# A change to a kernel

A Trainium2 kernel in raw Bass. Each change is traced through the code before it is run; then its result is given, and at the end why.

## The inputs

From the reference program:

~~~python
D_MODEL = 2048
BATCH = 1
SEQ = 256
DEPTH = 1
MIX_W = D_MODEL
GROUP_W = MIX_W // 4
HEAD_DIM = 64
CONV_A_CH = GROUP_W
CONV_A_K = 3
SWA_HEADS = GROUP_W // HEAD_DIM
SWA_KV_HEADS = 2
SWA_WINDOW = 128
SSM_D_INNER = GROUP_W
SSM_HEADDIM = 64
SSM_HEADS = SSM_D_INNER // SSM_HEADDIM
SSM_GROUPS = 2
SSM_STATE = 128
SSM_CONV_K = 4
SSM_CHUNK = 128
SSM_XBC = SSM_D_INNER + 2 * SSM_GROUPS * SSM_STATE
SB_HEADS = GROUP_W // HEAD_DIM
Q_BLOCK = 128
N_EXPERTS = 16
N_EXPERT_GROUPS = 4
EXPERTS_PER_GROUP = N_EXPERTS // N_EXPERT_GROUPS
TOPK_GROUPS = 1
TOP_K = 2
D_FF = 1024
MOE_BLOCK = 128
N_MOD = 6
EPS = 1e-6
IN_A = 3 * CONV_A_CH
IN_B = SWA_HEADS * HEAD_DIM + 2 * SWA_KV_HEADS * HEAD_DIM
IN_C = SSM_D_INNER + SSM_XBC + SSM_HEADS
IN_D = 3 * SB_HEADS * HEAD_DIM
IN_DIM = IN_A + IN_B + IN_C + IN_D
kernel_name = "hybrid_parallel_groups_adaln_moe"
_drawn_inputs = setup_inputs
def setup_inputs(seed: int = 0) -> dict:
    key = jax.random.key(seed)
    ks = jax.random.split(key, 32)
    f32 = jnp.float32
    L, D = DEPTH, D_MODEL
    def nrm(k, shape, scale):
        return jax.random.normal(k, shape, f32) * scale
    dt0 = jnp.exp(jax.random.uniform(ks[14], (L, SSM_HEADS), f32, math.log(1e-3), math.log(1e-1)))
    return {
        "x": nrm(ks[0], (BATCH, SEQ, D), 1.0),
        "c": nrm(ks[1], (BATCH, D), 1.0),
        "w_mod": nrm(ks[2], (L, D, N_MOD * D), 0.5 * D ** -0.5),
        "b_mod": nrm(ks[3], (L, N_MOD * D), 0.01),
        "norm1_g": 1.0 + nrm(ks[4], (L, D), 0.02),
        "norm2_g": 1.0 + nrm(ks[5], (L, D), 0.02),
        "w_in": nrm(ks[6], (L, D, IN_DIM), D ** -0.5),
        "w_out": nrm(ks[7], (L, MIX_W, D), MIX_W ** -0.5),
        "conv_a_w": nrm(ks[8], (L, CONV_A_K, CONV_A_CH), CONV_A_K ** -0.5),
        "gn_a": 1.0 + nrm(ks[9], (L, GROUP_W), 0.02),
        "attn_sinks": nrm(ks[10], (L, SWA_HEADS), 1.0),
        "gn_b": 1.0 + nrm(ks[11], (L, GROUP_W), 0.02),
        "ssm_conv_w": nrm(ks[12], (L, SSM_CONV_K, SSM_XBC), SSM_CONV_K ** -0.5),
        "ssm_conv_b": nrm(ks[13], (L, SSM_XBC), 0.01),
        "dt_bias": dt0 + jnp.log(-jnp.expm1(-dt0)),
        "a_log": jnp.log(jax.random.uniform(ks[15], (L, SSM_HEADS), f32, 1.0, 16.0)),
        "d_skip": 1.0 + nrm(ks[16], (L, SSM_HEADS), 0.1),
        "ssm_norm_g": 1.0 + nrm(ks[17], (L, SSM_D_INNER), 0.02),
        "gn_d": 1.0 + nrm(ks[18], (L, GROUP_W), 0.02),
        "router_w": nrm(ks[19], (D, N_EXPERTS), D ** -0.5),
        "router_bias": nrm(ks[20], (N_EXPERTS,), 0.01),
        "moe_w_gate": nrm(ks[21], (L, N_EXPERTS, D, D_FF), D ** -0.5),
        "moe_w_up": nrm(ks[22], (L, N_EXPERTS, D, D_FF), D ** -0.5),
        "moe_w_down": nrm(ks[23], (L, N_EXPERTS, D_FF, D), D_FF ** -0.5),
        "final_g": 1.0 + nrm(ks[24], (D,), 0.02),
    }
def setup_inputs(seed=0):
    import zlib
    import numpy as np
    out = dict(_drawn_inputs(seed))
    spreads = {}
    factors = {'gn_a': 35.52,
     'gn_b': 41.034,
     'ssm_conv_b': 4.682,
     'ssm_norm_g': 43.319,
     'gn_d': 33.188,
     'final_g': 8.312,
     'norm2_g': 4.732}
    for name, (base, spread) in spreads.items():
        noise = np.random.default_rng([zlib.crc32(name.encode()), seed]).standard_normal(out[name].shape)
        drawn = base * np.exp(spread * noise) if base else spread * noise
        out[name] = __import__('jax').numpy.asarray(drawn.astype(out[name].dtype))
    for name, factor in factors.items():
        out[name] = (out[name] * factor).astype(out[name].dtype)
    return out
~~~

## The kernel

This version passes the check below. Parts that the changes do not touch are left out, as marked.

~~~python
from contextlib import ExitStack
import numpy as np
import concourse.bass as bass
from concourse import mybir
F32 = mybir.dt.float32
I32 = mybir.dt.int32
ALU = mybir.AluOpType
ACT = mybir.ActivationFunctionType
AX = mybir.AxisListType.X
D = 2048
SEQ = 256
P = 128
NT = SEQ // P
KT = D // P
GW = 512
NE = 16
FF = 1024
EXPERT = D * FF
EPS = 1e-6
SLOT = 4096
NSLOT = 6
NSLOT_B = 4
# ... lines 23 to 26 left out
A_B, A_C, A_X = 0, 512, 1024
B_Q, B_KV = 1536, 2048
C_Z, C_XS, C_BC, C_DT = 2304, 2816, 3328, 3840
D_Q, D_K, D_V = 3848, 4360, 4872
# ... lines 31 to 56 stand in the diff
          ssm_conv_w, ssm_conv_b, dt_bias, a_log, d_skip, ssm_norm_g, gn_d, router_w, router_bias,
          moe_w_gate, moe_w_up, moe_w_down, final_g, out):
    ctx = ExitStack()
    with ctx:
        mem = ctx.enter_context(nc.sbuf_tensor("mem", [P, 53120], F32))
        itab = ctx.enter_context(nc.sbuf_tensor("itab", [1, 64], I32))
        ps = ctx.enter_context(nc.psum_tensor("ps", [P, 4096], F32))
        def at(start, *shape):
            n = int(np.prod(shape))
            a = mem[:, start:start + n]
            if len(shape) == 2:
                a = a.rearrange("p (a b) -> p a b", b=shape[1])
            elif len(shape) == 3:
                a = a.rearrange("p (a b c) -> p a b c", b=shape[1], c=shape[2])
            return a
        def bank(b, n=1):
            return ps[:, 512 * b:512 * (b + n)]
        H1 = NSLOT * SLOT
        ACC_A, ACC_B = H1 + 4096, H1 + 8192
        REST = H1 + 12288
        X1, YT, XG, CONST = REST, REST + 4096, REST + 8192, REST + 8192 + 6144
# ... lines 78 to 84 stand in the diff
        ab, ac, au = at(X1, 4, SEQ), at(X1 + 1024, 4, SEQ), at(X1 + 2048, 4, SEQ + 2)
        kdup = at(X1 + 3088, 2, SEQ)
        xraw = at(XG, 8, SEQ + 3)
        zg = at(XG, 4, SEQ)
        xc = at(XG + 2072, 8, SEQ)
# ... lines 90 to 95 stand in the diff
        seg = at(WC + 1024, 8, P)
        cum_e = at(WC + 2048, 8, P)
        cbm = at(WC + 3072, 2, P)
# ... lines 99 to 105 left out
        x1 = xtok
        xacc = at(YT, NT, D)
        xaT = h1T
        xg = [at(XG + 3072 * u, KT, 192) for u in range(2)]
        y_sb = at(H1, D)
# ... lines 111 to 114 left out
        def route(*shape):
            a = at(rt[0], *shape)
            rt[0] += int(np.prod(shape))
            return a
        probs, sel, chosen, second, gates, pos, posq = (route(NT, NE) for _ in range(7))
        gsc, gmask, q4, g8b, r1 = route(NT, 4), route(NT, 4), route(7, 8), route(8), route(NT)
        wdesc, cnt, cntq, ovr, ovc, ovx, shift_l = (route(NE) for _ in range(7))
# ... lines 122 to 141 left out
        ident, ones = small(P), small(P)
# ... lines 143 to 147 left out
        cols = small(P)
        rw = small(KT, NE)
        wdt = small(KT, 8)
        dtb, alog, sink, rbias, dsk8, dsk = small(8), small(8), small(8), small(NE), small(8), small(4)
        cond, mod1, a1 = small(16), small(32), small(16)
        sh2, a2 = small(16), small(16)
        ss, rs, rs2, rs3, eps = small(2), small(2), small(2), small(2), small(1)
# ... lines 155 to 160 left out
        c_c, c_n1, c_ca, c_cw, c_cb = 0, 16, 32, 44, 76
        c_gn = [84, 88, 92, 96]
        c_n2 = 100
        NPAR = 116
        sems = {}
        def ev(name):
            if name not in sems:
                sems[name] = ctx.enter_context(nc.semaphore(name))
            return sems[name]
        ITEMS = stream()
        where = {it: n for n, it in enumerate(ITEMS)}
        NITEMS = len(ITEMS)
# ... lines 173 to 187 stand in the diff
        def loop_sems(tag):
            return {n: ev(f"{tag}_{n}") for n in (
                "slot_used", "onehot_ready", "gathered", "xg_ready", "pg_transposed", "pg_ready", "silu_done",
                "hid_ready", "hid_transposed", "xg_scaled", "squared", "hidT_act", "hidT_dve", "y_ready", "combined", "added_lo", "added_hi")}
# ... lines 192 to 194 left out
        def _(sp):
            sp.dma_start(mem[0:16, XG:XG + P], c.rearrange("b (k p) -> (b k) p", p=P)).then_inc(ev("params_in"), 16)
            sp.dma_start(mem[16:32, XG:XG + P], norm1_g.rearrange("b (k p) -> (b k) p", p=P)).then_inc(ev("params_in"), 16)
            sp.dma_start(mem[32:44, XG:XG + P], conv_a_w.rearrange("b w (k p) -> (b w k) p", p=P)).then_inc(ev("params_in"), 16)
            sp.dma_start(mem[44:76, XG:XG + P], ssm_conv_w.rearrange("b w (k p) -> (b w k) p", p=P)).then_inc(ev("params_in"), 16)
            sp.dma_start(mem[76:84, XG:XG + P], ssm_conv_b.rearrange("b (k p) -> (b k) p", p=P)).then_inc(ev("params_in"), 16)
# ... lines 201 to 206 stand in the diff
                dst = at((n % NSLOT_B) * SLOT, SLOT)
# ... lines 208 to 213 stand in the diff
                        dst = dst.rearrange("p (k n) -> p k n", n=256)
                        src = w_in[0, :, B_KV:B_KV + 256].rearrange("(k p) n -> p k n", p=P)
                    else:
                        dst = dst.rearrange("p (k n) -> p k n", n=512)
                        src = w_in[0, half * 1024:(half + 1) * 1024, GROUPS[g]:GROUPS[g] + 512]\
                            .rearrange("(k p) n -> p k n", p=P)
                else:
                    _, n4, half = it
                    r0 = 1024 * (1 - half)
                    dst = dst.rearrange("p (k n) -> p k n", n=512)
                    src = w_out[0, r0:r0 + 1024, n4 * 512:(n4 + 1) * 512].rearrange("(k p) n -> p k n", p=P)
                sp.dma_start(dst, src).then_inc(slot_full[n % NSLOT_B], 16)
            def expert_chunk(j, start, sem=None, count=None):
                if sem is not None:
                    sp.wait_ge(sem, count)
                if j < 8:
                    w, first, pitch, width = (moe_w_gate, moe_w_up)[j % 2], (j // 2) * 512 * FF, FF, FF
                else:
                    w, first, pitch, width = moe_w_down, (j - 8) * 512, D, 512
                tiles = SLOT // width
                src = bass.AP(w.tensor, start + first, [[pitch, P], [P * pitch, tiles], [1, width]])
                dst = at((j % NSLOT) * SLOT, SLOT).rearrange("p (k n) -> p k n", n=width)
                sp.dma_start(dst, src).then_inc(slot_full[j % NSLOT], 16)
            for j in range(NSLOT):
                if j < NSLOT_B:
                    last = max(n for n in range(NITEMS) if n % NSLOT_B == j)
                    sp.wait_ge(*used(ITEMS[last]))
                elif j == NSLOT_B:
                    sp.wait_ge(ev("N_scaled0"), 1)
                    sp.wait_ge(ev("N_scaled1"), 1)
                    sp.wait_ge(ev("N_scaled2"), 1)
                    sp.wait_ge(ev("N_scaled3"), 1)
                expert_chunk(j, 0)
            with sp.Fori(0, NE // 2 - 1) as i:
# ... lines 248 to 252 left out
            for m in range(24 * (NE // 2 - 1), 12 * NE - 6):
                sp.wait_ge(main["slot_used"], m + 1)
                expert_chunk((m + 6) % 12, (m + 6) // 12 * EXPERT)
            sp.wait_ge(ev("main_done"), 1)
            n_over = sp.value_load(itab[0:1, 0:1], min_val=0, max_val=NOVER)
            with sp.If(n_over > 0):
                def first_element(at_v):
                    e = sp.value_load(itab[0:1, bass.ds(at_v, 1)], min_val=0, max_val=NE - 1)
                    return e * EXPERT, (e * 2) * (EXPERT // 2)
                start = first_element(32)
                for j in range(NSLOT):
                    expert_chunk(j, start[0])
                with sp.Fori(0, NOVER - 1) as v:
# ... lines 266 to 270 left out
                for j in range(NSLOT, 12):
                    expert_chunk(j, start[j // 8], over["slot_used"], 12 * (NOVER - 1) + j - NSLOT + 1)
            for n in range(4):
                t, half = divmod(n, 2)
                sp.wait_ge(ev("out_ready"), n + 1)
                sp.dma_start(out[0, t * P:(t + 1) * P, half * 1024:(half + 1) * 1024],
                             xacc[:, t, half * 1024:(half + 1) * 1024]).then_inc(ev("out_written"), 16)
# ... lines 278 to 285 stand in the diff
            nc.gpsimd.memset(strict, 1.0)
            nc.gpsimd.memset(ones, 1.0).then_inc(ev("masks_filled"), 1)
            pool.wait_ge(ev("masks_filled"), 1)
            def select(m, op, fill, base, step, mult, name):
                nc.gpsimd.affine_select(out=m, in_=m, compare_op=op, fill=fill, base=base,
                                        pattern=[[step, m.shape[1]]], channel_multiplier=mult)\
                  .then_inc(ev(name), 1)
            select(ident, ALU.not_equal, 1.0, 0, -1, 1, "ident_ready")
# ... lines 294 to 300 left out
            pool.wait_ge(ev("dist_cut"), 1)
            select(dist, ALU.is_gt, BIG, 0, 1, -1, "masks_ready")
            nc.gpsimd.iota(iota[:, 0:P], pattern=[[1, P]], base=0, channel_multiplier=0,
# ... lines 304 to 310 stand in the diff
        @block.scalar
        def _(act):
            links = [0]
            def link(ins):
                links[0] += 1
# ... lines 316 to 325 stand in the diff
            act.dma_start(alog, a_log[0].partition_broadcast(P)).then_inc(ev("small_in"), 16)
            act.dma_start(sink, attn_sinks[0].partition_broadcast(P)).then_inc(ev("small_in"), 16)
# ... lines 328 to 334 stand in the diff
            for t in range(NT):
                link(nc.scalar.activation(at(H1, D), xtok[:, t, :], ACT.Square, accum_out=ss[:, t:t + 1]))
            act.wait_ge(ev("eps_ready"), 1)
# ... lines 338 to 350 stand in the diff
                    two = bank(2 * (n % 2), 2)
                    if n == G_AX:
                        continue
                    act.wait_ge(proj_used, pe_no[s] + 1)
                    if n == G_BKV:
                        for kv in range(2):
                            for a in range(2):
# ... lines 358 to 365 stand in the diff
                        if n == G_Z:
                            act.wait_ge(ev("conv_done"), 1)
                        d, sc = dest[n]
                        f = ACT.Silu if n == G_Z else ACT.Copy
                        ins = nc.scalar.activation(d, two.rearrange("p (k n) -> p k n", n=SEQ), f, scale=sc)
                    ins.then_inc(ev("group_out"), 1)
                elif k == "D1":
# ... lines 373 to 375 left out
                    nc.scalar.activation(s_a, bank(4, 2).rearrange("p (h n) -> p h n", n=SEQ), ACT.Copy)
                    nc.scalar.activation(s_b.rearrange("p (a h) n -> p a h n", a=2),
                                         bank(6, 2).rearrange("p (a h n) -> p a h n", a=2, n=P)[:, :, 0:2, :],
                                         ACT.Copy).then_inc(ev("D_scores_out"), 1)
                    act.wait_ge(ev("D_scores_out"), n + 1)
                    link(nc.scalar.activation(t_all, s_all, ACT.Abs))
                    link(nc.scalar.activation(t_all, t_all, ACT.Exp, scale=-1.0))
                    nc.scalar.activation(t_all, t_all, ACT.Ln, bias=1.0).then_inc(ev("D_ln"), 1)
                elif k == "D2":
                    act.wait_ge(ev("D_logw"), n + 1)
                    nc.scalar.activation(s_all, s_all, ACT.Exp).then_inc(ev("D_exp"), 1)
                elif k in ("D3", "B3"):
                    act.wait_ge(ev(k[0] + "_mixed"), n + 1)
                    t0 = (12 if k == "D3" else 4) + 2 * n
                    nc.scalar.activation(yT[:, t0:t0 + 2, :], bank(7).rearrange("p (j n) -> p j n", n=SEQ),
                                         ACT.Copy).then_inc(ev(k[0] + "_out"), 1)
# ... lines 392 to 424 left out
                elif k == "M" and n == 0:
                    act.wait_ge(ev("M_summed0"), 1)
                    nc.scalar.activation(gate1_b, bank(4, 4), ACT.Copy).then_inc(ev("M_out0"), 1)
                elif k == "R":
# ... lines 429 to 438 left out
                    if n == 3:
                        act.wait_ge(ev("ss_summed"), 1)
                        nc.scalar.activation(rs2, ss, ACT.Sqrt, scale=1.0 / D, bias=eps).then_inc(ev("rms2"), 1)
                if s == ("N", 0):
# ... lines 443 to 445 left out
                    act.dma_start(xtok, x[0].rearrange("(t p) d -> p t d", p=P)).then_inc(ev("x_in"), 16)
# ... lines 447 to 449 left out
            nc.scalar.activation(gate2_b, bank(4, 4), ACT.Copy).then_inc(ev("M_out3"), 1)
            act.wait_ge(ev("M_summed2"), 1)
            act.dma_start(fin_b, final_g.partition_broadcast(P)).then_inc(ev("fin_in"), 16)
            def take_gathered(L, u, count):
                act.wait_ge(L["gathered"], count)
                for kt in range(KT):
                    ins = nc.scalar.activation(xg[u][:, kt, 0:P], bank(4, 4)[:, kt * P:(kt + 1) * P], ACT.Identity,
                                               scale=a2[:, kt:kt + 1], bias=sh2[:, kt:kt + 1])
                ins.then_inc(L["xg_scaled"], 1)
                act.wait_ge(L["xg_scaled"], count)
                nc.scalar.activation(xg[u][:, :, P:192], xg[u][:, :, 0:XH], ACT.Copy).then_inc(L["xg_ready"], 1)
# ... lines 461 to 470 left out
            def expert(L, i, u):
# ... lines 472 to 475 left out
                src = bank(4).rearrange("p (f n) -> p f n", n=P)
                nc.scalar.activation(hidT[:, 0:4, 0:P], src, ACT.Copy)
                nc.scalar.activation(hidT[:, 0:4, P:192], src[:, :, 0:XH], ACT.Copy).then_inc(L["hidT_act"], 1)
# ... lines 479 to 491 left out
            nc.scalar.activation(ssf, ss8, ACT.Copy).then_inc(ev("final_squared"), 1)
            act.wait_ge(ev("final_summed"), 1)
            nc.scalar.activation(rs3, ss, ACT.Sqrt, scale=1.0 / D, bias=eps).then_inc(ev("rms3"), 1)
# ... lines 495 to 529 stand in the diff
                    w = w.rearrange("p (k n) -> p k n", n=256)
                    kk, vv = two[:, 0:SEQ], two[:, 512:768]
                    for k in range(KT):
                        mm(kk, w[:, k, 0:P], h1T[:, k, :], start=(k == 0), stop=(k == KT - 1))
                    for t in range(NT):
                        for k in range(KT):
                            ins = mm(vv[:, t * P:(t + 1) * P], h1T[:, k, t * P:(t + 1) * P], w[:, k, P:256],
                                     start=(k == 0), stop=(k == KT - 1))
# ... lines 538 to 558 stand in the diff
            def values(w_a, w_b, v, head, done):
                for j in range(2):
                    for a in range(2):
                        o = bank(7)[64 * a:64 * a + 64, j * SEQ:(j + 1) * SEQ]
                        h = head(j, a)
                        mm(o, v[:, 0, h * 64:h * 64 + 64], w_a[:, 2 * a + j, :], start=True, stop=False)
                        ins = mm(o[:, P:SEQ], v[:, 1, h * 64:h * 64 + 64], w_b[:, 2 * a + j, :],
                                 start=False, stop=True)
                ins.then_inc(ev(done), 1)
            def router(n):
                for kt in range(4 * n, 4 * n + 4):
                    for t in range(NT):
                        ins = mm(bank(6)[:, t * NE:(t + 1) * NE], xaT[:, kt, t * P:(t + 1) * P], rw[:, kt, :],
                                 start=(kt == 0 and t == 0), stop=(kt == KT - 1 and t == 1), skip_group_check=True)
                return ins
            for s in STEPS:
                k, n = s[0], s[1]
# ... lines 576 to 585 stand in the diff
                        for a in range(2):
                            kT, qT = dk[64 * a:64 * a + 64, 2 * n + j, :], dq[64 * a:64 * a + 64, 2 * n + j, :]
                            mm(bank(4 + a)[:, j * SEQ:(j + 1) * SEQ], kT[:, 0:P], qT, start=True, stop=True)
                    for j in range(2):
                        for a in range(2):
                            kT, qT = dk[64 * a:64 * a + 64, 2 * n + j, :], dq[64 * a:64 * a + 64, 2 * n + j, :]
                            ins = mm(bank(6 + a)[:, j * P:(j + 1) * P], kT[:, P:SEQ], qT[:, P:SEQ],
                                     start=True, stop=True)
                    ins.then_inc(ev("D_scores"), 1)
                elif k == "D2":
                    pe.wait_ge(ev("D_softp"), n + 1)
                    for a in range(2):
                        mm(bank(4 + a), lower, t_a[:, 2 * a:2 * a + 2, :], start=True, stop=False)
                        mm(bank(4 + a).rearrange("p (j n) -> p j n", n=SEQ)[:, :, P:SEQ], ones,
                           t_b[:, 2 * a:2 * a + 2, :], start=False, stop=True)
                    mm(bank(6), lower, t_b, start=True, stop=True).then_inc(ev("D_sums"), 1)
                elif k == "D3":
                    pe.wait_ge(ev("group_out"), G_DV + 1)
                    pe.wait_ge(ev("D_weights"), n + 1)
                    values(s_a, s_b, dv, lambda j, a: 2 * (2 * n + j) + a, "D_mixed")
                elif k == "N":
# ... lines 607 to 609 left out
                    for j in range(4):
                        ins = mm(bank(4)[:, 0:SEQ], ones, squares[n][:, j, :], start=(j == 0), stop=(j == 3))
# ... lines 612 to 656 left out
                elif k == "B1":
                    pe.wait_ge(ev("group_out"), G_BKV + 1)
# ... lines 659 to 662 left out
                    for t, b0, width in ((1, 4, SEQ), (0, 6, P)):
                        for j in range(2):
                            for a in range(2):
                                rows = slice(64 * a, 64 * a + 64)
                                ins = mm(bank(b0 + a)[:, j * width:(j + 1) * width],
# ... lines 668 to 670 left out
                elif k == "B2":
                    pe.wait_ge(ev("B_probs"), n + 1)
                    for a in range(2):
                        for j in range(2):
                            h = 2 * a + j
                            tr(bank(4 + a)[:, j * SEQ:j * SEQ + P], s_b[:, h, :], ident)
                            tr(bank(4 + a)[:, j * SEQ + P:(j + 1) * SEQ], s_a[:, h, 0:P], ident)
                            ins = tr(bank(6)[:, h * P:(h + 1) * P], s_a[:, h, P:SEQ], ident)
                    ins.then_inc(ev("B_probsT"), 1)
                elif k == "B3":
                    pe.wait_ge(ev("B_probsT_out"), n + 1)
# ... lines 682 to 688 stand in the diff
                    else:
                        pe.wait_ge(ev("logits_read"), 1)
                    for q in range(4):
                        ins = mm(bank(4 + q), ones, a[:, q * 512:(q + 1) * 512], start=True, stop=True)
# ... lines 693 to 699 stand in the diff
                                 ones[:, 0:1], start=True, stop=True)
                    ins.then_inc(ev(f"M_summed{n}"), 1)
                elif k == "R":
                    pe.wait_ge(ev("x1_ready"), n + 1)
# ... lines 704 to 707 left out
                    for kk in range(4):
                        for t in range(NT):
                            kt = 4 * n + kk
                            ins = tr(bank(4, 2)[:, kk * SEQ + t * P:kk * SEQ + (t + 1) * P],
                                     x1[:, t, kt * P:(kt + 1) * P], ident)
                    ins.then_inc(ev("R_transposed"), 1)
                    if n == 1:
                        pe.wait_ge(ev("rw_sh_ready"), 1)
                        mm(bank(7)[:, 64:320], ones, rw_sh, start=True, stop=True)
# ... lines 717 to 721 left out
                elif k == "wo":
                    half = s[2]
                    if half == 0:
# ... lines 725 to 728 left out
                        elif n == 1:
                            pe.wait_ge(ev("group_out"), 10)
# ... lines 731 to 741 left out
                    ins.then_inc(proj_used, 1)
# ... lines 743 to 747 left out
            mm(bank(1)[:, 32:48], ones, chosen[:, 1, :], start=False, stop=True).then_inc(ev("r_pos"), 1)
# ... lines 749 to 776 left out
            def expert(L, i, u, base, fills):
                few0 = many(i * 2 + (base + 8 + u))
                few1 = many(i * 2 + (base + 9 + u))
                def chunk(j):
                    pe.wait_ge(slot_full[j % NSLOT], i * 64 + 16 * (fills[j % NSLOT] + 2 * u + j // NSLOT + 1))
# ... lines 782 to 801 left out
                def down(q):
                    w = chunk(8 + q).rearrange("p (k n) -> p k n", n=512)
                    def products(full):
                        for f in range(8):
                            for h in range(2):
                                cs = slice(256 * h, 256 * h + 256)
                                if full:
                                    ins = mm(bank(4 + q)[:, cs], hidT[:, f, XH * h:XH * h + P], w[:, f, cs],
                                             start=(f == 0 and h == 0), stop=(f == 7 and h == 1),
                                             skip_group_check=True)
# ... lines 812 to 864 left out
            with pe.If(n_over > 0):
# ... lines 866 to 868 left out
                with pe.Fori(0, NOVER // 2) as i:
                    for u in range(2):
                        expert(over, i, u, NE, [f + 2 * NE for f in FILLS])
                last_combine(over, NOVER)
        @block.vector
        def _(dve):
            V = nc.vector
            links = [0]
            def link(ins):
                links[0] += 1
                ins.then_inc(ev("dve_link"), 1)
                dve.wait_ge(ev("dve_link"), links[0])
            def tt(o, a, b, op):
                return V.tensor_tensor(o, a, b, op)
            def over_heads(a, n, w):
                return a.unsqueeze(1).broadcast_to([P, n, w])
            def over_cols(a, n, w):
                return a.unsqueeze(2).broadcast_to([P, n, w])
            def modulate(it):
                _, r, k = it
                w = arrived(dve, it)
                if k == 0:
                    dve.wait_ge(ev(f"bias_in{r}"), 16)
                else:
                    dve.wait_ge(mod_used, mod_no[it])
                V.scalar_tensor_tensor(acc[r], w, cond[:, k:k + 1], acc[r], ALU.mult, ALU.add).then_inc(mod_used, 1)
            V.memset(eps, EPS).then_inc(ev("eps_ready"), 1)
# ... lines 896 to 915 stand in the diff
                k, n = s[0], s[1]
                if k in ("g", "wo"):
                    at_item = where[s] + 1
                    while at_item < NITEMS and ITEMS[at_item][0] == "mod":
                        modulate(ITEMS[at_item])
                        at_item += 1
                if s == ("g", 10, 1):
                    dve.wait_ge(ev("group_out"), 10)
                    dve.wait_ge(proj_used, pe_no[s] + 1)
# ... lines 925 to 928 left out
                    for w in range(3):
                        for j in range(4):
                            cf = cols[:, c_ca + 4 * w + j:c_ca + 4 * w + j + 1]
                            if w == 0:
                                ins = V.tensor_scalar(ac[:, j, :], au[:, j, 0:SEQ], cf, None, ALU.mult)
                            else:
                                ins = V.scalar_tensor_tensor(ac[:, j, :], au[:, j, w:w + SEQ], cf, ac[:, j, :],
                                                             ALU.mult, ALU.add)
                        link(ins)
                    link(tt(yT[:, 0:4, :], ac, ab, ALU.mult))
                elif k == "D1":
                    dve.wait_ge(ev("D_ln"), n + 1)
                    link(V.scalar_tensor_tensor(t_all, s_all, 0.0, t_all, ALU.max, ALU.add))
# ... lines 942 to 952 left out
                elif k == "DT":
                    dve.wait_ge(ev("dt_done"), 1)
                    dve.wait_ge(ev("small_in"), 112)
                    tt(dtv.rearrange("p (t h) -> p t h", h=8), bank(7)[:, 0:16].rearrange("p (t h) -> p t h", h=8),
                       over_heads(dtb, NT, 8), ALU.add).then_inc(ev("dt_raw"), 1)
# ... lines 958 to 964 left out
                    dve.wait_ge(ev("group_out"), G_BC + 1)
# ... lines 966 to 977 left out
                elif k == "C0":
                    dve.wait_ge(ev("cum_done"), 1)
                    V.tensor_copy(cum, bank(7)[:, 0:16])
                    tt(da_u, over_heads(upper, 8, P), over_cols(da[:, 0:8], 8, P), ALU.mult).then_inc(ev("C_dau"), 1)
# ... lines 982 to 1019 left out
                elif k == "B1":
# ... lines 1021 to 1043 left out
                    tt(s_a, s_a, over_cols(mx[:, 4:8], 4, SEQ), ALU.subtract).then_inc(ev("B_shifted"), 1)
# ... lines 1045 to 1050 left out
                    tt(s_a, s_a, over_cols(den[:, 4:8], 4, SEQ), ALU.mult).then_inc(ev("B_probs"), 1)
                elif k == "N":
# ... lines 1053 to 1057 left out
                    elif n == 2:
                        dve.wait_ge(ev("C_y"), 2)
                        dve.wait_ge(ev("group_out"), G_Z + 1)
# ... lines 1061 to 1068 left out
                elif k == "wo" and s[2] == 1:
                    dve.wait_ge(proj_used, pe_no[s] + 1)
# ... lines 1071 to 1077 left out
                    tt(x1[:, :, c5], x1[:, :, c5], wo_tmp, ALU.add).then_inc(ev("x1_ready"), 1)
                elif s == ("M", 1):
                    dve.wait_ge(ev("M_summed1"), 1)
                    link(V.tensor_copy(sh2, bank(7)[:, 0:16]))
                    tt(rw_sh, rw, over_cols(sh2, KT, NE), ALU.mult).then_inc(ev("rw_sh_ready"), 1)
# ... lines 1083 to 1087 left out
            V.reduce_sum(ss, ss8, AX).then_inc(ev("ss_summed"), 1)
# ... lines 1089 to 1095 left out
            tt(probs, probs, over_heads(shift_l, NT, NE), ALU.add).then_inc(ev("logits_read"), 1)
# ... lines 1097 to 1130 left out
            tt(chosen, chosen, second, ALU.add).then_inc(ev("r_sel"), 1)
# ... lines 1132 to 1180 left out
            def add_combined(L, q, b, sem, count):
                dve.wait_ge(L["combined"], count)
                xq = xacc[:, :, q * 512:(q + 1) * 512]
                tt(xq, xq, bank(b, 2).rearrange("p (t n) -> p t n", n=512), ALU.add).then_inc(L[sem], 1)
            def expert(L, i, u, base):
# ... lines 1186 to 1192 left out
                src = bank(5).rearrange("p (f n) -> p f n", n=P)
                V.tensor_copy(hidT[:, 4:8, XH:192], src)
                V.tensor_copy(hidT[:, 4:8, 0:XH], src[:, :, XH:P]).then_inc(L["hidT_dve"], 1)
# ... lines 1196 to 1202 left out
            def start_pass(L, first):
# ... lines 1204 to 1206 left out
                V.memset(y_sb[:, 1024:D], 0.0).then_inc(L["y_ready"], 1)
# ... lines 1208 to 1227 left out
            V.reduce_sum(ss, ssf, AX).then_inc(ev("final_summed"), 1)
# ... lines 1229 to 1231 left out
            for t in range(NT):
                for h in range(2):
                    half = slice(h * 1024, (h + 1) * 1024)
# ... lines 1235 to 1254 left out
~~~

## The check

Each version is built for the chip and then run in the instruction-level simulator with its race detector on. The run must end, and the outputs must be finite and agree with the reference within bounds. A version can fail by a data race, a semaphore race, a deadlock, NaN or inf, wrong values, a read of memory that it has not written, or a refusal by the build. The simulator fills memory that was never written with NaN and refuses most reads of bytes that still belong to an earlier tile.

## Change 1, to the kernel above

~~~diff
--- before.py
+++ after.py
@@ -31,26 +31,25 @@
 GROUPS = [D_Q, D_K, D_V, C_XS, C_BC, B_Q, B_KV, C_Z, A_B, A_C, A_X]
 G_DQ, G_DK, G_DV, G_XS, G_BC, G_BQ, G_BKV, G_Z, G_AB, G_AC, G_AX = range(11)
 STEPS = [
-    ("g", 0, 0), ("g", 0, 1), ("g", 1, 0), ("g", 1, 1), ("D1", 0), ("g", 2, 0), ("D2", 0), ("g", 2, 1),
-    ("D3", 0), ("g", 3, 0), ("D1", 1), ("g", 3, 1), ("D2", 1), ("g", 4, 0), ("D3", 1), ("g", 4, 1),
-    ("N", 3), ("DT", 0), ("g", 5, 0), ("C0", 0), ("g", 5, 1), ("C1", 0), ("g", 6, 1), ("C2", 0),
-    ("g", 7, 0), ("C1", 1), ("g", 7, 1), ("C2", 1), ("g", 8, 0), ("N", 2), ("g", 8, 1), ("B1", 0),
-    ("g", 9, 0), ("B2", 0), ("g", 9, 1), ("B3", 0), ("g", 10, 0), ("B1", 1), ("g", 10, 1), ("B2", 1),
+    ("g", 3, 0), ("D1", 0), ("g", 3, 1), ("D2", 0), ("g", 4, 0), ("D3", 0), ("D1", 1), ("g", 4, 1),
+    ("D2", 1), ("g", 5, 0), ("D3", 1), ("N", 3), ("DT", 0), ("g", 5, 1), ("C0", 0), ("g", 6, 1), ("C1", 0),
+    ("g", 7, 0), ("C2", 0), ("g", 7, 1), ("C1", 1), ("g", 8, 0), ("C2", 1), ("g", 8, 1), ("N", 2),
+    ("g", 9, 0), ("B1", 0), ("g", 9, 1), ("B2", 0), ("g", 10, 0), ("B3", 0), ("B1", 1), ("g", 10, 1), ("B2", 1),
     ("wo", 0, 0), ("B3", 1), ("wo", 1, 0), ("N", 1), ("N", 0), ("M", 0), ("wo", 0, 1), ("M", 1),
     ("wo", 1, 1), ("wo", 2, 0), ("M", 2), ("R", 0), ("wo", 2, 1), ("R", 1), ("wo", 3, 0), ("R", 2),
     ("wo", 3, 1), ("R", 3), ("M", 3),
 ]
 def stream():
-    items = [("mod", 0, k) for k in range(KT)]
+    items = []
+    for j in range(KT // 2):
+        items += [("cols", 2 * j), ("first", j), ("cols", 2 * j + 1)]
     left = [("mod", r, k) for r in (1, 2) for k in range(KT)]
-    n = 0
     for s in STEPS:
         if s[0] in ("g", "wo"):
             items.append(s)
-            for _ in range(2 if n % 3 == 0 and n > 5 else 1):
+            for _ in range(2):
                 if left:
                     items.append(left.pop(0))
-            n += 1
     assert not left
     return items
 def trunk(nc, x, c, w_mod, b_mod, norm1_g, norm2_g, w_in, w_out, conv_a_w, gn_a, attn_sinks, gn_b,
@@ -78,7 +77,7 @@
         WC = NSLOT_B * SLOT
         WD = WC + 5120
         h1T = at(H1, KT, SEQ)
-        acc = [at(ACC_A, 4096), at(ACC_B, 4096), at(ACC_A, 4096)]
+        acc = [None, at(ACC_B, 4096), at(ACC_A, 4096)]
         xtok = at(X1, NT, D)
         yT = at(YT, KT, SEQ)
         dq, dk, dv = at(X1, 4, SEQ), at(X1 + 1024, 4, SEQ), at(X1 + 2048, NT, GW)
@@ -90,6 +89,12 @@
         bq = at(XG + 4120, 4, SEQ)
         rstd_b = at(XG + 5144, SEQ)
         vB = at(XG + 5400, NT, P)
+        PE_TILES = 6
+        prod = at(ACC_A, KT - PE_TILES, 2 * P)
+        red = at(ACC_A + 2560, NT, 2 * P)
+        diag = at(ACC_A + 3072, NT, P)
+        b1 = at(ACC_A + 3328, 32)
+        params_b = at(XG + P, P)
         params = at(XG, P)
         wo_tmp = at(XG, NT, GW)
         da_u = at(WC, 8, P)
@@ -173,15 +178,19 @@
         slot_full = [ev(f"slot_full{s}") for s in range(NSLOT)]
         mod_used, proj_used = ev("mod_used"), ev("proj_used")
         mods = [it for it in ITEMS if it[0] == "mod"]
-        pes = [it for it in ITEMS if it[0] != "mod"]
+        pes = [it for it in ITEMS if it[0] not in ("mod", "cols")]
         mod_no = {it: n for n, it in enumerate(mods)}
         pe_no = {it: n for n, it in enumerate(pes)}
-        FILLS = [len(range(s, NITEMS, NSLOT_B)) if s < NSLOT_B else 0 for s in range(NSLOT)]
+        def transfers(last, slot):
+            return sum(2 if it[0] == "cols" else 1 for n, it in enumerate(ITEMS[:last + 1]) if n % NSLOT_B == slot)
+        FILLS = [transfers(NITEMS - 1, s) for s in range(NSLOT)]
         def used(it):
+            if it[0] == "cols":
+                return ev("cols_summed"), it[1] + 1
             return (mod_used, mod_no[it] + 1) if it[0] == "mod" else (proj_used, pe_no[it] + 1)
         def arrived(eng, it):
             n = where[it]
-            eng.wait_ge(slot_full[n % NSLOT_B], 16 * (n // NSLOT_B + 1))
+            eng.wait_ge(slot_full[n % NSLOT_B], 16 * transfers(n, n % NSLOT_B))
             return at((n % NSLOT_B) * SLOT, SLOT)
         def bcast_rows(src, n, rows=P):
             return bass.AP(src.tensor, src.offset, [[0, rows], [1, n]])
@@ -201,6 +210,7 @@
             for i, g in enumerate((gn_a, gn_b, ssm_norm_g, gn_d)):
                 sp.dma_start(mem[84 + 4 * i:88 + 4 * i, XG:XG + P], g.rearrange("b (k p) -> (b k) p", p=P)).then_inc(ev("params_in"), 16)
             sp.dma_start(mem[100:116, XG:XG + P], norm2_g.rearrange("b (k p) -> (b k) p", p=P)).then_inc(ev("params_in"), 16)
+            sp.dma_start(mem[0:32, XG + P:XG + 2 * P], b_mod[:, 0:4096].rearrange("b (k p) -> (b k) p", p=P)).then_inc(ev("params_in"), 16)
             for n, it in enumerate(ITEMS):
                 if n >= NSLOT_B:
                     sp.wait_ge(*used(ITEMS[n - NSLOT_B]))
@@ -208,6 +218,17 @@
                 if it[0] == "mod":
                     _, r, k = it
                     src = w_mod[0, k * P:(k + 1) * P, r * 4096:(r + 1) * 4096]
+                elif it[0] == "cols":
+                    dst = dst.rearrange("p (r m n) -> p r m n", m=2, n=P)
+                    for m in range(2):
+                        src = w_mod[0, :, m * D + it[1] * P:m * D + (it[1] + 1) * P]
+                        sp.dma_start(dst[:, :, m, :], src.rearrange("(r p) n -> p r n", p=P))\
+                          .then_inc(slot_full[n % NSLOT_B], 16)
+                    continue
+                elif it[0] == "first":
+                    dst = dst[:, 0:2 * 3 * GW].rearrange("p (k n) -> p k n", k=2)
+                    src = w_in[0, it[1] * 2 * P:(it[1] + 1) * 2 * P, D_Q:D_Q + 3 * GW]\
+                        .rearrange("(k p) n -> p k n", p=P)
                 elif it[0] == "g":
                     _, g, half = it
                     if g == G_BKV:
@@ -278,8 +299,6 @@
             sp.wait_ge(ev("out_written"), 64)
         @block.gpsimd
         def _(pool):
-            nc.gpsimd.memset(acc[0], 0.0).then_inc(ev("acc_zeroed0"), 1)
-            nc.gpsimd.memset(acc[1], 0.0).then_inc(ev("acc_zeroed1"), 1)
             nc.gpsimd.memset(ident, 0.0)
             nc.gpsimd.memset(upper, 1.0)
             nc.gpsimd.memset(lower, 1.0)
@@ -304,7 +323,8 @@
                            allow_small_or_imprecise_dtypes=True)
             nc.gpsimd.iota(iota[:, P:192], pattern=[[1, XH]], base=0, channel_multiplier=0,
                            allow_small_or_imprecise_dtypes=True).then_inc(ev("masks_ready"), 1)
-            pool.wait_ge(ev("mod_cols"), 1)
+            nc.gpsimd.memset(acc[1], 0.0).then_inc(ev("acc_zeroed1"), 1)
+            pool.wait_ge(ev("h1_ready"), KT)
             nc.gpsimd.memset(acc[2], 0.0).then_inc(ev("acc_zeroed2"), 1)
             pool.wait_ge(ev("x1_ready"), 4)
             nc.gpsimd.tensor_copy(xacc, x1).then_inc(ev("xacc_ready"), 1)
@@ -316,10 +336,6 @@
                 ins.then_inc(ev("act_link"), 1)
                 act.wait_ge(ev("act_link"), links[0])
             act.dma_start(xtok, x[0].rearrange("(t p) d -> p t d", p=P)).then_inc(ev("x_in"), 16)
-            act.wait_ge(ev("acc_zeroed0"), 1)
-            act.dma_start(acc[0][0:1, :], b_mod[:, 0:4096]).then_inc(ev("bias_in0"), 16)
-            act.wait_ge(ev("acc_zeroed1"), 1)
-            act.dma_start(acc[1][0:1, :], b_mod[:, 4096:8192]).then_inc(ev("bias_in1"), 16)
             act.dma_start(wdt, w_in[0, :, C_DT:C_DT + 8].rearrange("(k p) n -> p k n", p=P)).then_inc(ev("small_in"), 16)
             act.dma_start(rw, router_w.rearrange("(k p) n -> p k n", p=P)).then_inc(ev("small_in"), 16)
             act.dma_start(dtb, dt_bias[0].partition_broadcast(P)).then_inc(ev("small_in"), 16)
@@ -328,7 +344,8 @@
             act.dma_start(rbias, router_bias.partition_broadcast(P)).then_inc(ev("small_in"), 16)
             act.dma_start(dsk8, d_skip[0].partition_broadcast(P)).then_inc(ev("small_in"), 16)
             act.wait_ge(ev("params_T"), 1)
-            nc.scalar.activation(cols[:, 0:NPAR], bank(0)[:, 0:NPAR], ACT.Copy).then_inc(ev("cols_ready"), 1)
+            nc.scalar.activation(b1, bank(6)[:, P:P + 32], ACT.Copy)
+            nc.scalar.activation(cols[:, 0:NPAR], bank(6)[:, 0:NPAR], ACT.Copy).then_inc(ev("cols_ready"), 1)
             act.wait_ge(ev("cols_ready"), 1)
             nc.scalar.activation(cond, cols[:, 0:16], ACT.Silu).then_inc(ev("cond_ready"), 1)
             act.wait_ge(ev("x_in"), 16)
@@ -338,13 +355,20 @@
             nc.scalar.activation(rs, ss, ACT.Sqrt, scale=1.0 / D, bias=eps).then_inc(ev("rms1"), 1)
             for b in range(4):
                 act.wait_ge(ev("xT"), b + 1)
-                nc.scalar.activation(h1T[:, 4 * b:4 * b + 4, :], bank(2 * b, 2).rearrange("p (k n) -> p k n", n=SEQ),
+                nc.scalar.activation(h1T[:, 4 * b:4 * b + 4, :], bank(2 * (b % 3), 2).rearrange("p (k n) -> p k n", n=SEQ),
                                      ACT.Copy).then_inc(ev("h1_raw"), 1)
-            act.wait_ge(ev("acc_zeroed2"), 1)
-            act.dma_start(acc[2][0:1, :], b_mod[:, 8192:12288]).then_inc(ev("bias_in2"), 16)
+            act.wait_ge(ev("acc_zeroed1"), 1)
+            act.dma_start(acc[1][0:1, :], b_mod[:, 4096:8192]).then_inc(ev("bias_in1"), 16)
             dest = {G_DQ: (dq, 0.125), G_DK: (dk, 1.0), G_DV: (dv, 1.0), G_XS: (xraw[:, 0:4, 3:], 1.0),
                     G_BC: (xraw[:, 4:8, 3:], 1.0), G_BQ: (bq, 0.125), G_Z: (zg, 1.0), G_AB: (ab, 1.0),
                     G_AC: (ac, 1.0)}
+            act.wait_ge(proj_used, KT // 2)
+            for n in range(3):
+                d, sc = dest[n]
+                src = bank(2 * n, 2).rearrange("p (a n) -> p a n", n=d.shape[2])
+                nc.scalar.activation(d, src, ACT.Copy, scale=sc).then_inc(ev("group_out"), 1)
+            act.wait_ge(ev("acc_zeroed2"), 1)
+            act.dma_start(acc[2][0:1, :], b_mod[:, 8192:12288]).then_inc(ev("bias_in2"), 16)
             for s in STEPS:
                 k, n = s[0], s[1]
                 if k == "g" and s[2] == 1:
@@ -358,8 +382,6 @@
                                 nc.scalar.activation(kdup[64 * a:64 * a + 64, kv, :], two[64 * kv:64 * kv + 64, 0:SEQ],
                                                      ACT.Copy)
                         ins = nc.scalar.activation(vB, two[:, 512:768].rearrange("p (t n) -> p t n", n=P), ACT.Copy)
-                    elif n == G_DV:
-                        ins = nc.scalar.activation(dv, two.rearrange("p (t n) -> p t n", n=GW), ACT.Copy)
                     else:
                         if n in (G_AB, G_AC):
                             act.wait_ge(ev("D_out"), 2)
@@ -495,35 +517,55 @@
         @block.tensor
         def _(pe):
             mm, tr = nc.tensor.matmul, nc.tensor.transpose
-            pe.wait_ge(ev("params_in"), 160)
+            pe.wait_ge(ev("params_in"), 176)
             pe.wait_ge(ev("ident_ready"), 1)
-            tr(bank(0)[:, 0:NPAR], params[0:NPAR, :], ident[0:NPAR, 0:NPAR]).then_inc(ev("params_T"), 1)
-            pe.wait_ge(ev("xn_ready"), 2)
+            tr(bank(6)[:, 0:NPAR], params[0:NPAR, :], ident[0:NPAR, 0:NPAR])
+            tr(bank(6)[:, P:P + 32], params_b[0:32, :], ident[0:32, 0:32]).then_inc(ev("params_T"), 1)
+            def cols_partly(k):
+                w = arrived(pe, ("cols", k)).rearrange("p (r m n) -> p r m n", m=2, n=P)
+                for r in range(PE_TILES):
+                    for m in range(2):
+                        mm(bank(6 + k % 2)[:, m:m + 1], w[:, r, m, :], cond[:, r:r + 1],
+                           start=(r == 0 and m == 0), stop=False, skip_group_check=True)
+            def cols_finish(k):
+                pe.wait_ge(ev("red_ready"), k + 1)
+                for m in range(2):
+                    ins = mm(bank(6 + k % 2)[:, m:m + 1], red[:, k % 2, m * P:(m + 1) * P], ones[:, 0:1],
+                             start=False, stop=(m == 1), skip_group_check=True)
+                ins.then_inc(ev("cols_summed"), 1)
+            def first_groups(k):
+                pe.wait_ge(ev("h1_ready"), k + 1)
+                w = arrived(pe, ("first", k // 2))[:, 0:2 * 3 * GW].rearrange("p (k n) -> p k n", k=2)[:, k % 2, :]
+                for m in range(8):
+                    mm(ps[:, m * SEQ:(m + 1) * SEQ], w[:, m * P:(m + 1) * P], h1T[:, k, :],
+                       start=(k == 0 and m % 2 == 0), stop=(k == KT - 1 and m % 2 == 1), skip_group_check=True)
+                for t in range(NT):
+                    ins = mm(bank(4 + t), h1T[:, k, t * P:(t + 1) * P], w[:, 2 * GW:3 * GW],
+                             start=(k == 0), stop=(k == KT - 1))
+                if k % 2 == 1:
+                    ins.then_inc(proj_used, 1)
+            pe.wait_ge(ev("cond_ready"), 1)
+            cols_partly(0)
+            pe.wait_ge(ev("diag_ready"), 2)
             for b in range(4):
-                if b == 0:
-                    pe.wait_ge(ev("cols_ready"), 1)
+                if b == 3:
+                    pe.wait_ge(ev("h1_raw"), 1)
                 for kk in range(4):
                     for t in range(NT):
                         k = 4 * b + kk
-                        ins = tr(bank(2 * b, 2)[:, kk * SEQ + t * P:kk * SEQ + (t + 1) * P],
-                                 xtok[:, t, k * P:(k + 1) * P], ident)
+                        ins = mm(bank(2 * (b % 3), 2)[:, kk * SEQ + t * P:kk * SEQ + (t + 1) * P],
+                                 xtok[:, t, k * P:(k + 1) * P], diag[:, t, :], start=True, stop=True)
                 ins.then_inc(ev("xT"), 1)
-            pe.wait_ge(mod_used, 14)
-            pe.wait_ge(ev("h1_raw"), 1)
-            for _ in range(6):
-                mm(bank(1), ones, xtok[:, 0, 0:512], start=True, stop=True)
-            pe.wait_ge(mod_used, 16)
-            for j in range(32):
-                ins = mm(bank(0)[:, j:j + 1], acc[0][:, j * P:(j + 1) * P], ones[:, 0:1], start=True, stop=True)
-            ins.then_inc(ev("mod_summed"), 1)
+            cols_finish(0)
+            pe.wait_ge(ev("h1_raw"), 4)
+            for k in range(1, KT):
+                cols_partly(k)
+                first_groups(k - 1)
+                cols_finish(k)
+            first_groups(KT - 1)
             def group(g, half):
                 if half == 0 or g == G_BKV:
-                    if g >= 2:
-                        pe.wait_ge(ev("group_out"), g - 1)
-                    elif g == 0:
-                        pe.wait_ge(ev("mod_cols"), 1)
-                    if g == 1:
-                        pe.wait_ge(ev("h1_raw"), 4)
+                    pe.wait_ge(ev("group_out"), g - 1)
                 w = arrived(pe, ("g", g, half))
                 two = bank(2 * (g % 2), 2)
                 if g == G_BKV:
@@ -538,21 +580,12 @@
                     ins.then_inc(proj_used, 1)
                     return
                 w = w.rearrange("p (k n) -> p k n", n=512)
-                if g == G_DV:
-                    for t in range(NT):
-                        for kk in range(8):
-                            k = 8 * half + kk
-                            ins = mm(two[:, t * 512:(t + 1) * 512], h1T[:, k, t * P:(t + 1) * P], w[:, kk, :],
-                                     start=(k == 0), stop=(k == KT - 1))
-                else:
-                    for kk in range(8):
-                        if g == 0:
-                            pe.wait_ge(ev("h1_ready"), 8 * half + kk + 1)
-                        for m in range(4):
-                            k = 8 * half + kk
-                            ins = mm(two[:, m * SEQ:(m + 1) * SEQ], w[:, kk, m * P:(m + 1) * P], h1T[:, k, :],
-                                     start=(k == 0 and m % 2 == 0), stop=(k == KT - 1 and m % 2 == 1),
-                                     skip_group_check=True)
+                for kk in range(8):
+                    for m in range(4):
+                        k = 8 * half + kk
+                        ins = mm(two[:, m * SEQ:(m + 1) * SEQ], w[:, kk, m * P:(m + 1) * P], h1T[:, k, :],
+                                 start=(k == 0 and m % 2 == 0), stop=(k == KT - 1 and m % 2 == 1),
+                                 skip_group_check=True)
                 ins.then_inc(proj_used, 1)
             def both(n):
                 return bank(n).rearrange("p (j n) -> p j n", n=P)
@@ -576,10 +609,8 @@
                 if k == "g":
                     group(n, s[2])
                 elif k == "D1":
-                    pe.wait_ge(ev("group_out"), 2)
-                    if n == 0:
-                        pe.wait_ge(ev("h1_raw"), 4)
-                    else:
+                    pe.wait_ge(ev("group_out"), 3)
+                    if n == 1:
                         pe.wait_ge(ev("D_logw"), 1)
                         pe.wait_ge(ev("D_out"), 1)
                     for j in range(2):
@@ -682,7 +713,7 @@
                     values(t_a, t_b, vB, lambda j, a: n, "B_mixed")
                 elif k == "M" and n in (0, 3):
                     a = acc[2][:, D:] if n else acc[1][:, 0:D]
-                    pe.wait_ge(mod_used, 48 if n else 32)
+                    pe.wait_ge(mod_used, 32 if n else 16)
                     if n == 0:
                         pe.wait_ge(ev("N_root0"), 1)
                         pe.wait_ge(ev("B_out"), 2)
@@ -693,7 +724,7 @@
                     ins.then_inc(ev(f"M_summed{n}"), 1)
                 elif k == "M":
                     a = acc[1][:, D:] if n == 1 else acc[2][:, 0:D]
-                    pe.wait_ge(mod_used, 32 if n == 1 else 48)
+                    pe.wait_ge(mod_used, 16 if n == 1 else 32)
                     pe.wait_ge(ev("M_out0"), 1)
                     for j in range(KT):
                         ins = mm(bank(7)[:, 16 * (n - 1) + j:16 * (n - 1) + j + 1], a[:, j * P:(j + 1) * P],
@@ -896,20 +927,24 @@
             dve.wait_ge(ev("cond_ready"), 1)
             V.memset(xraw[:, :, 0:3], 0.0)
             for k in range(KT):
-                modulate(("mod", 0, k))
-                if k == 3:
+                w = arrived(dve, ("cols", k)).rearrange("p (r n) -> p r n", n=2 * P)
+                link(tt(prod, w[:, PE_TILES:, :], over_cols(cond[:, PE_TILES:], KT - PE_TILES, 2 * P), ALU.mult))
+                V.reduce_sum(red[:, k % 2, :], prod.rearrange("p r n -> p n r"), AX).then_inc(ev("red_ready"), 1)
+                if k == 0:
                     dve.wait_ge(ev("rms1"), 1)
+                    dve.wait_ge(ev("ident_ready"), 1)
                     link(V.reciprocal(rs, rs))
                     for t in range(NT):
-                        V.tensor_scalar(xtok[:, t, :], xtok[:, t, :], rs[:, t:t + 1], None, ALU.mult)\
-                         .then_inc(ev("xn_ready"), 1)
-            dve.wait_ge(ev("mod_summed"), 1)
-            V.tensor_copy(mod1, bank(0)[:, 0:32]).then_inc(ev("mod_cols"), 1)
-            dve.wait_ge(ev("mod_cols"), 1)
-            link(V.scalar_tensor_tensor(a1, mod1[:, 16:32], 1.0, cols[:, c_n1:c_n1 + 16], ALU.add, ALU.mult))
-            dve.wait_ge(ev("h1_raw"), 4)
-            for k in range(KT):
-                V.tensor_scalar(h1T[:, k, :], h1T[:, k, :], a1[:, k:k + 1], mod1[:, k:k + 1], ALU.mult, ALU.add)\
+                        V.tensor_scalar(diag[:, t, :], ident, rs[:, t:t + 1], None, ALU.mult)\
+                         .then_inc(ev("diag_ready"), 1)
+                dve.wait_ge(ev("cols_summed"), k + 1)
+                link(tt(mod1[:, 2 * k:2 * k + 2], bank(6 + k % 2)[:, 0:2], b1.rearrange("p (m k) -> p k m", m=2)[:, k, :],
+                        ALU.add))
+                link(V.scalar_tensor_tensor(a1[:, k:k + 1], mod1[:, 2 * k + 1:2 * k + 2], 1.0,
+                                            cols[:, c_n1 + k:c_n1 + k + 1], ALU.add, ALU.mult))
+                if k % 4 == 0:
+                    dve.wait_ge(ev("h1_raw"), k // 4 + 1)
+                V.tensor_scalar(h1T[:, k, :], h1T[:, k, :], a1[:, k:k + 1], mod1[:, 2 * k:2 * k + 1], ALU.mult, ALU.add)\
                  .then_inc(ev("h1_ready"), 1)
             strict4 = over_heads(strict, 4, P)
             for n_step, s in enumerate(STEPS):
~~~

### Trace

**1. Diff inventory.**
- `STEPS`: groups 0 to 2 leave; D, C, N and B steps move.
- `stream()`: 16 "cols" and 8 "first" items, two mods after each step.
- `acc[0]` removed; `prod`, `red`, `diag`, `b1` in ACC_A; `params_b` at XG+128.
- `pes`, `transfers`, `FILLS`, `used`, `arrived` recounted.
- sync queue: an eleventh parameter DMA, and new "cols" and "first" loads.
- gpsimd: acc[0] memset gone, acc[1] memset moved, acc[2] waits `h1_ready` 16.
- scalar: bias DMAs moved, bank 6 parameter copies, h1T copies over banks 0-5, three group copies.
- tensor: `cols_partly`, `cols_finish`, `first_groups`, diag products; G_DV branch gone; mod counts 16/32.
- vector: column loop with `red_ready`, `diag_ready`, per-k `h1_ready`.

**2. Space in ACC_A.** `prod` is 10*256 = 2560 words, `red` 512 to 3072, `diag` 256 to 3328, `b1` 32 to 3360, under 4096. The Pool memset of acc[2] covers all of it after `h1_ready` 16. The last `red` read precedes `cols_summed` 16, the last `diag` read precedes `xT` 4 and so `h1_raw` 4, and `b1` and `prod` are read by the vector queue before the last `h1_ready`. The memset is ordered.

**3. Parameters.** The DMAs are c, norm1, two conv weights, the conv bias, four gains, norm2 and b_mod: 11*16 = 176, matching the wait. `params_T` rides the second transpose, and PE matmuls complete in program order. `V.memset(xraw[:, :, 0:3])` touches XG+0..2 but follows `cond_ready`, hence both transposes. ACT reads bank 6 columns 0:116 and 128:160, all written. `b1` precedes the instruction raising `cols_ready`, whose completion gates `cond_ready`; ScalarE is a strict FIFO.

**4. Arithmetic of the columns.** A slot is [16, 2, 128]: m=0 is shift column block k, m=1 scale block k. PE covers r 0..5 with `cond[:, r:r+1]`; the vector queue multiplies r 6..15 and reduces over r; `ones[:,0:1]` sums partitions. `b1` viewed as "p k m" gives rows k and 16+k, matching shift and scale. `a1` uses mod1 2k+1, and the final affine 2k. Right.

**5. Does the split accumulation survive in PSUM?** In `cols_partly`, only r=0, m=0 has start. By the Trainium skill's PSUM page that clears the bits of the whole bank in the written quadrants, so column 1's first product overwrites, and later ones add. Between partly(k) and finish(k), `first_groups` writes banks 0-5 only (8*256 columns = banks 0-3, then 4 and 5). Nothing clears bank 6 or 7 in between.

**6. Reuse of banks 6 and 7.** partly(2) restarts bank 6; has the vector read for k=0 finished? PE earlier ran first_groups(0), which waits `h1_ready` 1, raised after that read. A middle trip: partly(9) follows first_groups(7), which waits `h1_ready` 8, closing the k=7 read of bank 7. After the last, first_groups(15) waits 16 before D1 uses banks 6-7. partly(0) waits `cond_ready`, after ACT's bank 6 reads.

**7. The diag products.** xtok.T @ diag(rs) scales each token while transposing, so xtok needs no in-place scaling. Batches use banks 0-1, 2-3, 4-5, 0-1; the fourth waits `h1_raw` 1, and first_groups(0) follows `h1_raw` 4. `ident` is guarded by `ident_ready`, and `ones` by the Pool wait on `masks_filled` before that select. `rs` is linked before use.

**8. `red` and `prod` reuse.** At k=2 the vector queue rewrites red[0]; it has waited `cols_summed` 1 and 2, so PE has read it. `prod` is rewritten after waiting on `cols_summed`, which follows `red_ready` of the same reduce. The two-input multiply starts both operands on partition 0. The PSUM add has a single PSUM tensor.

**9. Slots by hand.** Items 0..5: cols0, first0, cols1, cols2, first1, cols3. Item 4 waits cols0 (`cols_summed` 1); its finish needs only slot 0. Item 5 waits first0 (`proj_used` 1): first_groups(1) runs after partly(2), whose item 3 is loaded. Item 8, cols5, waits `proj_used` 2, met by first_groups(3) after partly(4), item 6. Last: item 23, cols15, waits first6, `proj_used` 7, met by first_groups(13) after partly(14), item 21. No cycle. Slot 0 receives cols0 (2 transfers), first1 (1), so waits are 32, then 48; slot 1 first0 16, then cols3 48. Every wait is the full total, so the two DMAs sharing one semaphore, the DMA page's hazard, cannot meet it early. `cols_summed` implies both readers are done: PE by order, vector through `red_ready`.

**10. Mods and totals.** STEPS has 15 g and 8 wo items; 32 mods go out two at a time, ending after ("wo",0,0), so the assert holds. The total is 24+23+32 = 79, and the last four are wo items. `mod_no` starts at 0 for r=1, giving waits 16 and 32. FILLS counts the double transfers; slots 4 and 5 get 0.

**11. First groups and the scalar queue.** D_Q, D_K and D_V are contiguous, 3848 to 5384, so 1536 columns fit. ACT waits `proj_used` 8, exactly the eighth odd k, then copies banks 0-1, 2-3, 4-5 with a = 4, 4, 2. These overwrite xtok, whose reads ended by `xT` 4. ACT blocks next on `acc_zeroed2`; Pool needs only `h1_ready` 16, already given. Group 3 waits `group_out` 2 for banks 2-3, group 4 waits 3, and D1 waits 3 for banks 4-5.

**12. Reordered steps.** Is some wait pointing at a later step? DT needs `group_out` 5, from g4,1, earlier. N 2 needs 8, from g7,1, earlier. B1 needs 7, from g6,1. G_Z needs `conv_done`; the vector queue's DT step precedes it. G_AB needs `D_out` 2, from D3,1. ("g",10,1) needs 10, from g9,1. Adjacent D3,0 and D1,1: PE waits `D_out` 1, raised by ACT's D3 step before its D1 step. N 3 to DT and B3,0 to B1,1 rest on lines left out; the removed `group_out` waits between them referred to earlier group copies, so they did not order those banks.

**13. Masks.** Removing `acc_zeroed0` drops no mask guard: `acc_zeroed1` now follows the mask instructions on Pool, and ACT waits it before its group copies.

**14. Weighing.** No printed line yields a fault. The riskiest access is PE's restart of bank 6 or 7 against the vector read, closed by `pe.wait_ge(ev("h1_ready"), k + 1)`. The residual risk is hidden waits around the moved N, DT and B steps. The forecast is a pass.

Verdict before the run: it passes the check (chance of passing: 85 in 100).

### Result

The version failed with a data race.

~~~text
PsumBankConflict: PSUM bank conflict (core 0): PE WRITE(ps) and the earlier DVE READ(ps) both use PSUM bank 7, partitions 0-31, and nothing orders them: the earlier instruction is DVE instruction #288 and engine PE is only synchronized with DVE instructions through #287.
Prior Instruction I-5239 : DVE TensorCopy wait:S[M_summed1]>=1 out=[dt.float32@mem_set+52916:[[53120, 128], [1, 16]]] in=[dt.float32@ps_set+3584:[[4096, 128], [1, 16]]]  update:S[dve_link]++1
Current Instruction I-2487 :  PE Matmult wait:S[M_out0]>=1 out=[dt.float32@ps_set+3600:[[4096, 128], [1, 1]]] in=[dt.float32@mem_set+51328:[[53120, 128], [1, 1]], dt.float32@mem_set+28672:[[53120, 128], [1, 128]]] start_tensor_calc=True stop_tensor_calc=True tile_size=(128, 128) tile_position=(0, 0) 
~~~

## Trying a fix

The message: DVE's copy of bank 7 columns 0:16 into `sh2` (after `M_summed1`) is unordered against PE's first product of step ("M", 2), at column 16 of that bank (3600 - 3584). PE waits there only for `mod_used` and `M_out0`, and `M_out0` precedes ("M", 1). In the old stream the last mods followed ("wo", 1, 1). The vector queue runs them after its ("M", 1) step, so count 48 ordered the copy. With two mods after every step the last follow ("wo", 0, 0), so count 32 is reached before the copy. A repair needs a wait for that read. `rw_sh_ready` serves: its instruction follows the linked copy. Of the other M steps, 1 waits for `M_out0`, raised by the bank 4-7 copy, and 3 for `logits_read`.

~~~diff
--- before.py
+++ after.py
@@ -726,4 +726,6 @@
                     a = acc[1][:, D:] if n == 1 else acc[2][:, 0:D]
                     pe.wait_ge(mod_used, 16 if n == 1 else 32)
+                    if n == 2:
+                        pe.wait_ge(ev("rw_sh_ready"), 1)
                     pe.wait_ge(ev("M_out0"), 1)
                     for j in range(KT):
~~~

`rw_sh_ready` is raised once, after the vector queue has waited on `dve_link` for the `sh2` copy, so PE's bank 7 write is ordered after the read. No cycle shows: the vector step needs `M_summed1` and ("wo", 0, 1), both earlier on PE. No count or space changes. The likely remaining risk is a bank 7 or router hazard in later steps behind left-out lines, though the mod waits gave no order there before. A pass is expected. Chance of passing: 87 in 100.

The patched version passed the check.

The run confirms that waiting for `rw_sh_ready` before step M 2 removes the conflict and that no further fault was hidden behind it in this check; the patched version was not run on a chip. That no cycle arises rests in part on left-out lines of the vector queue's ("wo", 0, 1) step; the run ended, which bears it out. The patch cures the fault. It orders slightly more than the read: PE also waits for the `rw_sh` multiply, so these products now come after it. The new order of mods is kept.

## Why change 1 failed

The deciding rule is in the Trainium skill's PSUM page: two engines must be kept apart per bank and quadrant, even on disjoint columns. Before the change, `pe.wait_ge(mod_used, 32 if n == 1 else 48)` protected the read only through the place of the last mods in the vector queue. A chip does not arbitrate; overlapping accesses would raise `PSUM_COLLISION` and can corrupt the read. Whether they overlap in time there was not run.

The trace in hindsight. Step 10 recounted `pe.wait_ge(mod_used, 16 if n == 1 else 32)` as a total and stopped. It did not ask what else the old 48 ordered. Step 10 itself states that the mods end after `("wo",0,0)`; set beside `STEPS`, where `("M", 1)` comes later and `("M", 2)` later still, and beside the printed copy of bank 7 into `sh2`, that was enough to find the fault.

Step 12 followed moved D, DT, N and B steps but never visited the M steps, whose order in `STEPS` is unchanged while their protection moved. Its remark on removed `group_out` waits fits only B3,0 and B1,1: N 3 and DT were adjacent before the change too. Step 6 checked the reuse of banks 6 and 7 only around the column loop, up to D1. Step 14 therefore named the wrong riskiest access, and its claim that no printed line yields a fault is false.

The recounts of slots, `proj_used` and the total 79 hold.

To carry over. When work counted by a semaphore is moved earlier in an engine's order, check every wait on that count for the other reads and writes it also ordered. Here the total 48 became 32 correctly, yet stopped covering a read of the same PSUM bank.
